# A change to a kernel

A Trainium2 kernel in Tile. Each change is traced through the code before it is run; then its result is given, and at the end why.

## The inputs

From the reference program:

~~~python
D_MODEL = 1024
BATCH = 1
SEQ = 256
DEPTH = 1
GRID_W = 64
DA_HEADS = 4
DA_HEAD_DIM = 64
DA_V_DIM = 2 * DA_HEAD_DIM
DA_WIDTH = DA_HEADS * DA_V_DIM
Q_BLOCK = 128
ROPE_THETA = 10000.0
NA_HEADS = 8
NA_HEAD_DIM = 64
NA_WIDTH = NA_HEADS * NA_HEAD_DIM
NA_KH_MAX = 8
NA_KW = 16
N_BRANCHES = 2
IN_COLS = 3 * DA_WIDTH + 3 * NA_WIDTH + N_BRANCHES * D_MODEL
IN_SPLITS = (DA_WIDTH, 2 * DA_WIDTH, 3 * DA_WIDTH,
             3 * DA_WIDTH + NA_WIDTH, 3 * DA_WIDTH + 2 * NA_WIDTH,
             3 * DA_WIDTH + 3 * NA_WIDTH)
N_EXPERTS = 32
TOP_K = 4
D_EXPERT = 1024
SWIGLU_ALPHA = 1.702
SWIGLU_LIMIT = 7.0
MOE_BLOCK = 256
LN_EPS = 1e-5
RMS_EPS = 1e-5
DEEPNORM_ALPHA = (2 * DEPTH) ** 0.25
DEEPNORM_BETA = (8 * DEPTH) ** -0.25
kernel_name = "hybrid_diffattn_natten_moe_deepnorm"
_drawn_inputs = setup_inputs
def setup_inputs(seed: int = 0) -> dict:
    key = jax.random.key(seed)
    ks = jax.random.split(key, 24)
    L = DEPTH
    f32 = jnp.float32
    def nrm(k, shape, s):
        return jax.random.normal(k, shape, f32) * s
    col_scale = jnp.concatenate([
        jnp.ones((2 * DA_WIDTH,), f32), jnp.full((DA_WIDTH,), DEEPNORM_BETA, f32),
        jnp.ones((2 * NA_WIDTH,), f32), jnp.full((NA_WIDTH,), DEEPNORM_BETA, f32),
        jnp.ones((N_BRANCHES * D_MODEL,), f32)])
    return {
        "x": nrm(ks[0], (BATCH, SEQ, D_MODEL), 1.0),
        "w_in": nrm(ks[1], (L, D_MODEL, IN_COLS), D_MODEL ** -0.5) * col_scale,
        "b_in": nrm(ks[2], (L, IN_COLS), 0.02),
        "lambda_q1": nrm(ks[3], (L, DA_HEAD_DIM), 0.1),
        "lambda_k1": nrm(ks[4], (L, DA_HEAD_DIM), 0.1),
        "lambda_q2": nrm(ks[5], (L, DA_HEAD_DIM), 0.1),
        "lambda_k2": nrm(ks[6], (L, DA_HEAD_DIM), 0.1),
        "subln_g": 1.0 + nrm(ks[7], (L, DA_V_DIM), 0.02),
        "rpb": nrm(ks[8], (L, NA_HEADS, 2 * NA_KH_MAX - 1, 2 * NA_KW - 1), 0.02),
        "w_branch_da": nrm(ks[9], (L, DA_WIDTH, D_MODEL), DA_WIDTH ** -0.5),
        "w_branch_na": nrm(ks[10], (L, NA_WIDTH, D_MODEL), NA_WIDTH ** -0.5),
        "w_out": nrm(ks[11], (L, D_MODEL, D_MODEL), D_MODEL ** -0.5) * DEEPNORM_BETA,
        "ln1_g": 1.0 + nrm(ks[12], (L, D_MODEL), 0.02),
        "ln1_b": nrm(ks[13], (L, D_MODEL), 0.02),
        "w_router": nrm(ks[14], (L, D_MODEL, N_EXPERTS), D_MODEL ** -0.5),
        "b_router": nrm(ks[15], (L, N_EXPERTS), 0.01),
        "w_mlp1": nrm(ks[16], (L, N_EXPERTS, D_MODEL, 2 * D_EXPERT), D_MODEL ** -0.5),
        "b_mlp1": nrm(ks[17], (L, N_EXPERTS, 2 * D_EXPERT), 0.02),
        "w_mlp2": nrm(ks[18], (L, N_EXPERTS, D_EXPERT, D_MODEL), D_EXPERT ** -0.5) * DEEPNORM_BETA,
        "b_mlp2": nrm(ks[19], (L, N_EXPERTS, D_MODEL), 0.02),
        "ln2_g": 1.0 + nrm(ks[20], (L, D_MODEL), 0.02),
        "ln2_b": nrm(ks[21], (L, D_MODEL), 0.02),
    }
def setup_inputs(seed=0):
    import zlib
    import numpy as np
    out = dict(_drawn_inputs(seed))
    spreads = {}
    factors = {'lambda_q1': 4.462,
     'lambda_k1': 3.372,
     'lambda_q2': 47.733,
     'subln_g': 4.156,
     'rpb': 48.772,
     'b_router': 3.014,
     'b_mlp1': 8.0,
     'b_mlp2': 6.504,
     'ln2_g': 8.718,
     'ln2_b': 8.107}
    for name, (base, spread) in spreads.items():
        noise = np.random.default_rng([zlib.crc32(name.encode()), seed]).standard_normal(out[name].shape)
        drawn = base * np.exp(spread * noise) if base else spread * noise
        out[name] = __import__('jax').numpy.asarray(drawn.astype(out[name].dtype))
    for name, factor in factors.items():
        out[name] = (out[name] * factor).astype(out[name].dtype)
    return out
~~~

## The kernel

This version passes the check below. Parts that the changes do not touch are left out, as marked.

~~~python
import math
from contextlib import ExitStack
import concourse.bass as bass
import concourse.tile as tile
from concourse import mybir
from concourse._compat import with_exitstack
from concourse.masks import make_identity
F32 = mybir.dt.float32
F32R = mybir.dt.float32r
I32 = mybir.dt.int32
AF = mybir.ActivationFunctionType
ALU = mybir.AluOpType
AX = mybir.AxisListType
T = 256
D = 1024
NE = 32
CAP = 64
RING = 11
SPL = 4
AHEAD = (4, 7)
ALPHA = 2.0 ** 0.25
LN_EPS = 1e-5
LAM_INIT = 0.8 - 0.6 * math.exp(-0.3 * 0)
LIMIT = 7.0
SIG = 1.702
NEG = -1.0e30
@with_exitstack
def block_kernel(ctx: ExitStack, tc: tile.TileContext, x, xT, w_in, cols_in, b_v, lam_v,
                 rpbx, w_da, w_na, w_out, ln1_g, ln1_b, w_router, b_router,
                 w1, b1, w2, b2, ln2_g, ln2_b, consts, out):
    nc = tc.nc
    keep = ctx.enter_context(tc.tile_pool(name="keep", bufs=1))
    ringp = ctx.enter_context(tc.tile_pool(name="ring", bufs=RING))
    splp = ctx.enter_context(tc.tile_pool(name="spl", bufs=SPL))
    big = ctx.enter_context(tc.tile_pool(name="big", bufs=1))
    pp = ctx.enter_context(tc.tile_pool(name="pp", bufs=1, space=bass.MemoryType.PSUM))
    def act(o, i, f=AF.Copy, **kw):
        return nc.scalar.activation(o, i, f, **kw)
    def tt(o, a, b, op):
        return nc.vector.tensor_tensor(out=o, in0=a, in1=b, op=op)
    def bc(src, parts=128):
        n = src.shape[-1]
        return bass.AP(tensor=src.tensor, offset=src.offset, ap=[[0, parts], [1, n]])
# ... lines 44 to 53 left out
    N1 = len(chunks)
    def m1c(e, c):
        return w1[e, c * 128:(c + 1) * 128, :].rearrange("(k p) c -> p k c", p=128), 1
    def m2c(e, c):
        return w2[e, c * 256:(c + 1) * 256, :].rearrange("(p k) c -> p k c", p=128), 2
    seq = []
    for e in range(NE + 1):
        if e < NE:
            seq += [("m1", e, c) for c in range(8)]
        if e:
            seq += [("m2", e - 1, c) for c in range(4)]
    for kind, e, c in seq:
        chunks.append((m1c if kind == "m1" else m2c)(e, c))
    NCH = len(chunks)
    ring = {}
    EXTRA = tuple(N1 + j for j in AHEAD)
    queue = [i for i in range(NCH) if i not in EXTRA]
    home = {}
    def spl_tile():
        return splp.tile([128, 2048], F32, name="ring2", tag="sp")
    def an_tile():
        return big.tile([128, 2048], F32, name="ring3", tag="an")
    def ring_tile():
        return ringp.tile([128, 2048], F32, name="ring")
    def feed(where=ring_tile, i=None, eng=nc.sync):
        if i is None:
            if not queue:
                return
            i = queue.pop(0)
        src, k = chunks[i]
        t = where()
        v = t.rearrange("p (k c) -> p k c", k=k)
        if i == 0:
            for j in range(4):
                eng.dma_start(v[:, j], src[:, j])
                load_x(j)
        elif i < 3:
            for j in range(2):
                eng.dma_start(v[:, 2 * j:2 * j + 2], src[:, 2 * j:2 * j + 2])
        else:
            eng.dma_start(v, src)
        ring[i] = t
        home[i] = where
    def refill(i):
        if i not in EXTRA:
            feed(home[i])
    parts = {}
    def split_tile():
        t = splp.tile([128, 2, 1024], F32R, name="sp", tag="sp")
        return t[:, 0], t[:, 1]
    def split(i):
        if i < N1 and (i, 0) not in parts:
            for u in range(2):
                s = ring[i][:, u * 1024:(u + 1) * 1024]
                ws = split_tile()
                act(ws[0], s)
                tt(ws[1], s, ws[0].bitcast(F32), ALU.subtract)
                k = chunks[i][1] // 2
                parts[i, u] = [w.rearrange("p (k c) -> p k c", k=k) for w in ws]
    def wsplit(i):
        k = chunks[i][1] // 2
        p = [parts.pop((i, u)) for u in range(2)]
        return [lambda r, cols=slice(None), n=n: p[r // k][n][:, r % k, cols] for n in range(2)]
    ident = keep.tile([128, 128], F32, name="ident")
    lstrict = keep.tile([128, 128], F32, name="lstrict")
    ones = keep.tile([128, 128], F32, name="ones")
    eps = keep.tile([128, 1], F32, name="eps")
    warm = keep.tile([128, 1], F32, name="warm")
    maskM = keep.tile([128, 2, NE], F32, name="maskM")
    gates = keep.tile([128, 2, NE], F32, name="gates")
    posm = keep.tile([128, 2, NE], F32, name="posm")
    most = keep.tile([1, 1], I32, name="most")
    wr = keep.tile([128, 8, NE], F32, name="wr")
    br = keep.tile([NE, 2], F32, name="br")
# ... lines 128 to 133 left out
    def preload(f, after):
        act(warm[0:1], after, f, scale=0.0, bias=eps[0:1])
    after = {}
    def at(key, f, *a):
        after.setdefault(key, []).append((f, a))
    def run_after(key):
        for f, a in after.pop(key, ()):
            f(*a)
    p1_scope = ctx.enter_context(ExitStack())
    p1 = p1_scope.enter_context(tc.tile_pool(name="p1", bufs=1))
    xTt = big.tile([128, 8, T], F32, name="xTt", tag="an")
    col = keep.tile([128, 57], F32, name="col")
    binT, gcol, g1col, b1col = col[:, 0:40], col[:, 40:41], col[:, 41:49], col[:, 49:57]
    cst = p1.tile([128, 2 * T + 64], F32, name="cst")
    cs = cst[:, 0:2 * T].rearrange("p (a t) -> p a t", a=2)
    msk = cst[:, 2 * T:]
    lamt = p1.tile([128, 4, 64], F32, name="lamt")
    def load_x(q):
        nc.sync.dma_start(xTt[:, 2 * q:2 * q + 2],
                          xT[256 * q:256 * q + 256, :].rearrange("(k p) t -> p k t", p=128))
    p = pp.tile([128, 512], F32, name="tp", bufs=1)
    for j in range(10):
        nc.tensor.matmul(p[:, 0:128], lhsT=ones, rhs=ones, start=True, stop=True)
    bv = [p1.tile([128, 1, 512], F32, name="bv", tag="nb", bufs=3) for j in range(2)]
# ... lines 158 to 166 left out
    XH = big.tile([128, 8, T], F32R, name="XH", tag="xh")
    XL = big.tile([128, 8, T], F32R, name="XL", tag="xl")
# ... lines 169 to 178 left out
    nlam = p1.tile([128, 1], F32, name="nlam")
    lt = p1.tile([128, 2, 64], F32, name="lt")
    ls = p1.tile([128, 2], F32, name="ls")
    def neg_lam():
        tt(lt[:, 0], lamt[:, 0], lamt[:, 1], ALU.mult)
        tt(lt[:, 1], lamt[:, 2], lamt[:, 3], ALU.mult)
        nc.vector.tensor_reduce(out=ls, in_=lt, axis=AX.X, op=ALU.add)
        act(ls, ls, AF.Exp)
        tt(nlam, ls[:, 1:2], ls[:, 0:1], ALU.subtract)
        nc.vector.tensor_scalar(nlam, nlam, -LAM_INIT, None, op0=ALU.add)
        nc.vector.tensor_scalar(gcol, gcol, 1.0 - LAM_INIT, None, op0=ALU.mult)
    qk_da = big.tile([128, 8, T], F32, name="qk_da", tag="qkd")
    qk_na = big.tile([128, 8, T], F32, name="qk_na", tag="qkn")
    vt = [big.tile([128, 2, 512], F32, name=f"v{j}") for j in range(2)]
    pj = {}
    def proj_t(i):
        g, s = divmod(i, 2)
        wh, wl = wsplit(i)
        if s == 0:
            pj[g] = pp.tile([128, 4, T], F32, name="pj", bufs=2)
        for k in range(4):
            kk = s * 4 + k
            for c in range(4):
                cc = slice(c * 128, (c + 1) * 128)
                for j, (a, b) in enumerate(((wh, XH), (wl, XH), (wh, XL))):
                    nc.tensor.matmul(pj[g][:, c], lhsT=a(k, cc), rhs=b[:, kk],
                                     start=(kk == 0 and j == 0 and c % 2 == 0),
                                     stop=(kk == 7 and j == 2), skip_group_check=True)
    def proj_v(i):
        g, s = divmod(i, 2)
        wh, wl = wsplit(i)
        if s == 0:
            pj[g] = pp.tile([128, 2, 512], F32, name="pj", bufs=2)
# ... lines 212 to 219 left out
    def evac_t(g, dst, f=AF.Identity):
        for c in range(4):
            act(dst[:, c], pj[g][:, c], f, bias=binT[:, 4 * g + c:4 * g + c + 1])
    def rope(dst, g):
        cb = cs[:, 0:1].to_broadcast([128, 2, T])
        for u in range(2):
            qb = p1.tile([128, 2, T], F32, name="qb", tag="pr", bufs=2)
# ... lines 227 to 229 left out
            tm = p1.tile([128, 2, T], F32, name="tm", tag="w", bufs=2)
# ... lines 231 to 236 left out
    def evac_v(g, j):
        tt(vt[j], pj[g], bv[j].to_broadcast([128, 2, 512]), ALU.add)
    SC, W, WT = {}, {}, {}
    aTsq = big.tile([128, 2, 4, T], F32, name="aTsq", tag="nh")
    aT, sq = aTsq[:, 0], aTsq[:, 1]
    PV = {}
    def da_scores(h):
        for c in range(2):
            SC[h, c] = pp.tile([128, 2, T], F32, name="sc", bufs=2)
        for q in range(2):
            for c in range(2):
                cc = slice(c * 64, (c + 1) * 64)
                nc.tensor.matmul(SC[h, c][:, q], lhsT=qk_da[cc, h, q * 128:(q + 1) * 128],
                                 rhs=qk_da[cc, 4 + h, :], start=True, stop=True)
    def da_softmax(h):
        pr = {}
        sms = {}
        for c in range(2):
            sc = SC.pop((h, c))
            sm = sms[c] = p1.tile([128, 4, 2], F32, name="sm", bufs=4)
            nc.vector.tensor_reduce(out=sm[:, 0], in_=sc, axis=AX.X, op=ALU.max)
            nc.vector.tensor_scalar(sm[:, 1], sm[:, 0], -0.125, None, op0=ALU.mult)
            pr[c] = p1.tile([128, 2, T], F32, name="pr", bufs=2)
# ... lines 260 to 263 left out
        W[h] = p1.tile([128, 2, T], F32, name="w", bufs=2)
# ... lines 265 to 269 left out
    def w_transpose(key):
        w = W.pop(key)
        tp = pp.tile([128, 2, T], F32, name="tp", bufs=1)
        for q in range(2):
            for k in range(2):
                nc.tensor.transpose(tp[:, k, q * 128:(q + 1) * 128], w[:, q, k * 128:(k + 1) * 128], ident)
        WT[key] = p1.tile([128, 2, T], F32, name="wt", bufs=2)
        act(WT[key], tp)
    def da_pv(h):
        wt = WT.pop(h)
        pv = pp.tile([128, T], F32, name="pv", bufs=1)
        for k in range(2):
            nc.tensor.matmul(pv, lhsT=vt[0][:, k, h * 128:(h + 1) * 128], rhs=wt[:, k],
                             start=(k == 0), stop=(k == 1))
        act(aT[:, h], pv)
        act(sq[:, h], aT[:, h], AF.Square)
    AA = big.tile([128, 2, 4, T], F32R, name="AA", tag="an")
    AH, AL = AA[:, 0], AA[:, 1]
    def da_norm(u):
        hh = slice(2 * u, 2 * u + 2)
        ms = pp.tile([128, 2, T], F32, name="tp", bufs=1)
        nc.tensor.matmul(ms, lhsT=ones, rhs=sq[:, hh], start=True, stop=True)
        rs = p1.tile([128, 2, T], F32, name="tm", tag="w", bufs=2)
        act(rs, ms, AF.Sqrt, scale=1.0 / 128.0, bias=eps)
        nc.vector.reciprocal(out=rs, in_=rs)
        nc.vector.scalar_tensor_tensor(out=rs, in0=aT[:, hh], scalar=gcol, in1=rs,
                                       op0=ALU.mult, op1=ALU.mult)
        act(AH[:, hh], rs)
        tt(AL[:, hh], rs, AH[:, hh].bitcast(F32), ALU.subtract)
    NB = {}
    def na_bias(h):
        NB[h] = p1.tile([128, 2, T], F32, name="nb", bufs=3)
        nc.sync.dma_start(NB[h], rpbx[h].rearrange("(q p) k -> p q k", p=128))
        v = NB[h].rearrange("p q (r c) -> p (q r) c", c=64)
        nc.gpsimd.tensor_tensor(out=v, in0=v, in1=msk[:, None, :].to_broadcast([128, 8, 64]), op=ALU.add)
    def na_scores(h):
        rr = slice((h % 2) * 64, (h % 2) * 64 + 64)
        SC["n", h] = pp.tile([128, 2, T], F32, name="sc", bufs=2)
        for q in range(2):
            nc.tensor.matmul(SC["n", h][:, q], lhsT=qk_na[rr, h // 2, q * 128:(q + 1) * 128],
                             rhs=qk_na[rr, 4 + h // 2, :], start=True, stop=True)
    def na_softmax(h):
        sc = SC.pop(("n", h))
        nb = NB.pop(h)
        s = p1.tile([128, 2, T], F32, name="pr", bufs=2)
        nc.vector.scalar_tensor_tensor(out=s, in0=sc, scalar=0.125, in1=nb, op0=ALU.mult, op1=ALU.add)
        sm = p1.tile([128, 4, 2], F32, name="sm", bufs=4)
        nc.vector.tensor_reduce(out=sm[:, 0], in_=s, axis=AX.X, op=ALU.max)
        nc.vector.tensor_scalar(sm[:, 1], sm[:, 0], -1.0, None, op0=ALU.mult)
        w = p1.tile([128, 2, T], F32, name="w", bufs=2)
# ... lines 320 to 325 left out
    NN = []
    def na_alloc():
        n = big.tile([128, 2, 4, T], F32R, name="NN", tag="nh")
        NN.extend((n[:, 0], n[:, 1]))
    def na_pv(h):
        wt = WT.pop(("n", h))
        r = (h % 2) * 64
        if h % 2 == 0:
            PV["n"] = pp.tile([128, T], F32, name="pv", bufs=1)
        pv = PV["n"]
        for k in range(2):
            nc.tensor.matmul(pv[r:r + 64], lhsT=vt[1][:, k, h * 64:(h + 1) * 64], rhs=wt[:, k],
                             start=(k == 0), stop=(k == 1), skip_group_check=True)
        if h % 2 == 1:
            act(NN[0][:, h // 2], pv)
            tt(NN[1][:, h // 2], pv, NN[0][:, h // 2].bitcast(F32), ALU.subtract)
    G = {}
    YB = {}
    MT = {}
    def gate_alloc(n):
        G[n] = big.tile([128, 8, T], F32, name="gate" + n, tag={"a": "qkd", "b": "qkn"}[n])
    def gate(n, g, half, f):
        evac_t(g, G[n][:, 4 * half:4 * half + 4], f)
    def branch(i):
# ... lines 350 to 352 left out
        y = pp.tile([128, 4, T], F32, name="pj", bufs=2)
# ... lines 354 to 361 left out
    def gate_a(half):
        y = YB[half, 0]
        for u in range(2):
            g = slice(4 * half + 2 * u, 4 * half + 2 * u + 2)
            tt(G["a"][:, g], G["a"][:, g], y[:, 2 * u:2 * u + 2], ALU.mult)
    def merge(half):
        y = YB[half, 1]
        if half == 0:
            MT["h"] = big.tile([128, 8, T], F32R, name="MH", tag="xh")
            MT["l"] = big.tile([128, 8, T], F32R, name="ML", tag="xl")
        gb = G["b"]
        for u in range(2):
            g = slice(4 * half + 2 * u, 4 * half + 2 * u + 2)
            tt(gb[:, g], gb[:, g], y[:, 2 * u:2 * u + 2], ALU.mult)
            tt(gb[:, g], gb[:, g], G["a"][:, g], ALU.add)
            act(MT["h"][:, g], gb[:, g])
            tt(MT["l"][:, g], gb[:, g], MT["h"][:, g].bitcast(F32), ALU.subtract)
    OUT = {}
    def outproj(steps):
        ws = {s: wsplit(24 + s) for s in steps}
        if 0 in steps:
            for t in range(2):
                for h in range(2):
                    nm = ("sc", "sc", "tp", "pv")[2 * t + h]
                    OUT[t, h] = pp.tile([128, 512], F32, name=nm, bufs=2 if nm == "sc" else 1)
        for t in range(2):
            tk = slice(t * 128, (t + 1) * 128)
            for h in range(2):
                hs = slice(h * 512, (h + 1) * 512)
                for s in steps:
                    wh, wl = ws[s]
                    for k in range(2):
                        kk = 2 * s + k
                        for j, (a, b) in enumerate(((MT["h"], wh), (MT["h"], wl), (MT["l"], wh))):
                            nc.tensor.matmul(OUT[t, h], lhsT=a[:, kk, tk], rhs=b(k, hs),
                                             start=(kk == 0 and j == 0), stop=(kk == 7 and j == 2),
                                             skip_group_check=True)
    late = {}
    def late_loads():
        late["x"] = big.tile([128, 2, D], F32, name="xres", tag="an")
        nc.sync.dma_start(late["x"], x.rearrange("(q p) d -> p q d", p=128))
        for nm, src in (("g", ln1_g), ("b", ln1_b)):
            late[nm] = big.tile([128, D], F32, name="ln" + nm, tag="v" + str(int(nm == "b")))
            nc.sync.dma_start(late[nm], bc(src))
    def router_loads():
        nc.sync.dma_start(wr, w_router.rearrange("(k p) e -> p k e", p=128))
        nc.sync.dma_start(br[:, 0:1], b_router.rearrange("(e o) -> e o", o=1))
    def router_fold():
        p = pp.tile([128, 512], F32, name="tp", bufs=1)
        for k in range(8):
            nc.tensor.matmul(p[:NE, 0:1], lhsT=wr[:, k], rhs=b1col[:, k:k + 1], start=(k == 0), stop=(k == 7))
        tt(br[:, 1:2], br[:, 0:1], p[:NE, 0:1], ALU.add)
        tt(wr, wr, g1col.rearrange("p (k o) -> p k o", o=1).to_broadcast([128, 8, NE]), ALU.mult)
    at(2, rope, qk_da[:, 0:4], 0)
    at(5, neg_lam)
# ... lines 417 to 448 left out
    at(23, late_loads)
    at(23, lambda: preload(AF.Sqrt, G["b"][0:1, 7, 0:1]))
    for i in range(N1):
        if i + 1 < N1:
            split(i + 1)
        if i < 20:
            (proj_v if i // 2 in (2, 5) else proj_t)(i)
        elif i < 24:
            branch(i)
        elif i < 26:
            outproj((i - 24,))
        elif i == 27:
            outproj((2, 3))
        refill(i)
        if i == N1 - 1:
            for j in range(SPL):
                feed(spl_tile)
        run_after(i)
        if i == 18:
            p1_scope.close()
            p2 = ctx.enter_context(tc.tile_pool(name="p2", bufs=1))
            extra_scope = ctx.enter_context(ExitStack())
            extra = extra_scope.enter_context(tc.tile_pool(name="extra", bufs=len(EXTRA)))
            for j in EXTRA:
                feed(lambda: extra.tile([128, 2048], F32, name="extra"), j, nc.gpsimd)
    slot = p2.tile([128, CAP], F32, name="slot")
    slotp = p2.tile([128, 1], F32, name="slotp")
    stack = p2.tile([128, NE], F32R, name="stack")
    for j in range(2):
        nc.gpsimd.iota(slotp[j * CAP:(j + 1) * CAP], pattern=[[0, 1]], base=1, channel_multiplier=1,
                       allow_small_or_imprecise_dtypes=True)
    for j in range(3):
        nc.vector.tensor_copy(stack[j * NE:(j + 1) * NE], ident[:NE, :NE])
    alid = p2.tile([128, 128], F32, name="alid")
    nc.gpsimd.iota(slot, pattern=[[1, CAP]], base=1, channel_multiplier=0,
                   allow_small_or_imprecise_dtypes=True)
    nc.gpsimd.tensor_scalar(alid, ident, ALPHA, None, op0=ALU.mult)
    order = ctx.enter_context(ExitStack())
    order.enter_context(tc.manual_schedule())
    xs1 = [big.tile([128, 2, D], F32R, name=f"x1{j}", tag=("qkd", "qkn")[j]) for j in range(2)]
    x1 = big.tile([128, 2, D], F32, name="x1", tag="nh")
    xn = late["x"]
    st = [keep.tile([128, 2, 6], F32, name="bnst", bufs=2) for t in range(2)]
    mv = [keep.tile([128, 4], F32, name="bnmv", bufs=2) for t in range(2)]
    def cut(h):
        return slice(h * 512, (h + 1) * 512)
    def residual(t, h):
        v = x1[:, t, cut(h)]
        nc.vector.scalar_tensor_tensor(out=v, in0=xn[:, t, cut(h)], scalar=ALPHA, in1=OUT[t, h],
                                       op0=ALU.mult, op1=ALU.add)
        nc.vector.bn_stats(out=st[t][:, h, :], in_=v)
    def normal(t):
        m = mv[t]
        nc.vector.bn_aggr(out=m[:, 0:2], in_=st[t])
        act(m[:, 2:3], m[:, 1:2], AF.Sqrt, bias=eps)
        nc.vector.reciprocal(out=m[:, 3:4], in_=m[:, 2:3])
        for h in range(2):
            nc.vector.tensor_scalar(xn[:, t, cut(h)], x1[:, t, cut(h)], m[:, 0:1], m[:, 3:4],
                                    op0=ALU.subtract, op1=ALU.mult)
    def affine(t, h, eng=nc.vector):
        v = x1[:, t, cut(h)]
        eng.tensor_tensor(out=v, in0=xn[:, t, cut(h)], in1=late["g"][:, cut(h)], op=ALU.mult)
        eng.tensor_tensor(out=v, in0=v, in1=late["b"][:, cut(h)], op=ALU.add)
    x1T = big.tile([128, 8, T], F32, name="x1T", tag="xh")
    lgs = {}
    def x1_high(t, h):
        act(xs1[0][:, t, cut(h)], x1[:, t, cut(h)])
    def x1_low(t, h):
        tt(xs1[1][:, t, cut(h)], x1[:, t, cut(h)], xs1[0][:, t, cut(h)].bitcast(F32), ALU.subtract)
    def turn(t):
        pt = [pp.tile([128, 4, 128], F32, name="sc", bufs=2) for u in range(2)]
        for u in range(2):
            for k in range(4):
                nc.tensor.transpose(pt[u][:, k], xn[:, t, (4 * u + k) * 128:(4 * u + k + 1) * 128], ident)
            act(x1T[:, 4 * u:4 * u + 4, t * 128:(t + 1) * 128], pt[u])
    def logits(t):
        pl = pp.tile([128, 512], F32, name="tp", bufs=1)
        for k in range(8):
            nc.tensor.matmul(pl[:NE, 0:128], lhsT=wr[:, k], rhs=x1T[:, k, t * 128:(t + 1) * 128],
                             start=(k == 0), stop=(k == 7))
        lt_ = keep.tile([NE, 128], F32, name="lgT", bufs=1)
        act(lt_, pl[:NE, 0:128], AF.Identity, bias=br[:, 1:2])
        lgs[t] = lt_
    def logits_rows(t):
        p = pp.tile([128, 512], F32, name="pv", bufs=1)
        nc.tensor.transpose(p[:, 0:NE], lgs[t], ident[:NE, :NE])
        lgs[t] = p
    def choose(t):
        pl = lgs[t][:, 0:NE]
        m8 = keep.tile([128, 8], F32, name="m8", bufs=2)
        nc.vector.max(out=m8, in_=pl)
        nm = keep.tile([128, 2], F32, name="nm", bufs=2)
        lr = keep.tile([128, NE], F32, name="lr", bufs=2)
        top = keep.tile([128, 8], F32, name="top", bufs=2)
        nc.vector.memset(top[:, 4:8], -3.0e38)
        nc.vector.tensor_copy(top[:, 0:4], m8[:, 0:4])
        nc.vector.match_replace(out=lr, in_to_replace=top, in_values=pl, imm_value=-3.4e38)
        tt(maskM[:, t], lr, pl, ALU.not_equal)
        lg = keep.tile([128, NE], F32, name="lg", bufs=2)
        nc.vector.tensor_copy(lg, pl)
        nc.vector.tensor_scalar(nm[:, 0:1], m8[:, 0:1], -1.0, None, op0=ALU.mult)
        lgs[t] = lg, nm
    PC = {}
    def count(t):
        PC[t] = pp.tile([128, 512], F32, name="sc", bufs=2)
        if t == 1:
            nc.tensor.matmul(PC[t][:, 0:NE], lhsT=ones, rhs=maskM[:, 0], start=True, stop=False)
        nc.tensor.matmul(PC[t][:, 0:NE], lhsT=lstrict, rhs=maskM[:, t], start=(t == 0), stop=True)
    def place(t):
        nc.vector.scalar_tensor_tensor(out=posm[:, t], in0=PC[t][:, 0:NE], scalar=1.0, in1=maskM[:, t],
                                       op0=ALU.add, op1=ALU.mult)
    def softmax_gates():
        for t in range(2):
            lg, nm = lgs[t]
            ex = keep.tile([128, NE], F32, name="ex", bufs=2)
            act(ex, lg, AF.Exp, bias=nm[:, 0:1])
            nc.vector.scalar_tensor_tensor(out=ex, in0=ex, scalar=1.0, in1=maskM[:, t], op0=ALU.mult,
                                           op1=ALU.mult, accum_out=nm[:, 1:2])
            nc.vector.reciprocal(out=nm[:, 1:2], in_=nm[:, 1:2])
            nc.vector.tensor_scalar(gates[:, t], ex, nm[:, 1:2], None, op0=ALU.mult)
            if t == 1:
                preload(AF.Sigmoid, ex[0:1, 0:1])
        pn = pp.tile([128, 512], F32, name="pv", bufs=1)
        for t in range(2):
            nc.tensor.matmul(pn[0:1, 0:NE], lhsT=ones[:, 0:1], rhs=maskM[:, t], start=(t == 0), stop=(t == 1))
        cmax = keep.tile([1, 1], F32, name="cmax")
        nc.vector.tensor_reduce(out=cmax, in_=pn[0:1, 0:NE], axis=AX.X, op=ALU.max)
        nc.vector.tensor_copy(most, cmax)
    P, XS, HP, HS, OP, AS, GT, GS = {}, {}, {}, {}, {}, {}, {}, {}
    def gather_alloc(g):
        P[g] = p2.tile([128, 2, 4, CAP], F32R, name="P", bufs=2)
        XS[g] = big.tile([128, 8, 4, CAP], F32, name="XS", tag=("xh", "xl")[g % 2])
    def pick(g, ts=slice(0, 2)):
        v = posm[:, ts, 4 * g:4 * g + 4].rearrange("p t (e o) -> p t e o", o=1)
        n = slot.rearrange("p (o u c) -> p o u c", o=1, u=1)
        shape = [128, v.shape[1], 4, CAP]
        return tt(P[g][:, ts], n.to_broadcast(shape), v.to_broadcast(shape), ALU.is_equal)
    def gather_mm(g, k):
        px = pp.tile([128, 4, CAP], F32, name="pv" if k % 2 else "tp", bufs=1)
        for j in range(2):
            for t in range(2):
                nc.tensor.matmul(px, lhsT=xs1[j][:, t, k * 128:(k + 1) * 128], rhs=P[g][:, t],
                                 start=(j + t == 0), stop=(j + t == 2))
        act(XS[g][:, k], px)
    rows = p2.tile([128, 512], F32R, name="rows")
    def token_rows():
        z = p2.tile([128, 2, 3, NE], F32, name="z")
        hi = z[:, :, 0].bitcast(F32R)
        nc.vector.tensor_copy(hi, gates)
        tt(z[:, :, 1], gates, z[:, :, 0], ALU.subtract)
        nc.vector.tensor_copy(z[:, :, 2], posm)
        nc.vector.memset(rows[0:64, 256:512].bitcast(F32), 0.0)
        nc.vector.memset(rows[64:96, 0:256].bitcast(F32), 0.0)
        return z
    def token_rows_turn(z):
        p = pp.tile([128, 2, 128], F32, name="pv", bufs=1)
        for t in range(2):
            nc.tensor.transpose(p[0:96, t], z[:, t].rearrange("p a e -> p (a e)"), ident)
        v = p.rearrange("p t n -> p (t n)")
        act(rows[0:64, 0:256], v[0:64])
        act(rows[64:96, 256:512], v[64:96])
    def onehot(e):
        p = pp.tile([128, 512], F32, name="pv", bufs=1)
        nc.tensor.matmul(p, lhsT=stack[0:96, e:e + 1].to_broadcast([96, 128]), rhs=rows[0:96], start=True, stop=True)
        GT[e] = p2b.tile([128, 256], F32R, name="GT", bufs=2)
        nc.vector.tensor_scalar(GT[e], p[:, 256:512], slotp[:, 0:1], None, op0=ALU.is_equal)
        GS[e] = keep.tile([128, 1], F32, name="GS", bufs=3)
        w = p2b.tile([128, 4 * CAP], F32, name="as", bufs=2)
        nc.vector.scalar_tensor_tensor(out=w, in0=GT[e].bitcast(F32), scalar=1.0, in1=p[:, 0:256], op0=ALU.mult,
                                       op1=ALU.mult, accum_out=GS[e])
    bT = []
    def bias_load():
        bT.append(big.tile([NE, 2048], F32, name="b1r", tag="xl"))
        nc.gpsimd.dma_start(bT[0], b1)
    def bias_turn():
        v = bT.pop().rearrange("e (h j p k s) -> e h s k j p", h=2, j=2, k=2, s=2)
        p = pp.tile([128, 2, 2, 2, 2, NE], F32, name="tp", bufs=1)
        for h in range(2):
            for s in range(2):
                for k in range(2):
                    for j in range(2):
                        nc.tensor.transpose(p[:, h, s, k, j], v[:, h, s, k, j], ident[:NE, :NE])
        bT.append(p2.tile([128, 2, 8, NE], F32, name="bT", bufs=1))
        act(bT[0], p.rearrange("p h s k j e -> p h (s k j) e"))
    def m1(i, e, c):
        if c == 0:
            for h in range(2):
                HP[h] = pp.tile([128, 512], F32, name="sc", bufs=2)
        for h in range(2):
            for j in range(2):
                n = h * 1024 + j * 512
                ins = nc.tensor.matmul(HP[h][j * CAP:(j + 1) * CAP], lhsT=XS[e // 4][:, c, e % 4],
                                       rhs=ring[i][:, n:n + 512], start=(c == 0), stop=(c == 7),
                                       skip_group_check=True)
        refill(i)
        if c == 7:
            HS[e] = big.tile([128, 2, 512], F32, name="hs", tag=f"v{e % 2}")
            act(HS[e][:, 0], HP[0])
            nc.vector.tensor_copy(HS[e][:, 1], HP[1])
        return ins
    def activate(e):
        AS[e] = p2b.tile([128, 4, 2, CAP], F32, name="AS", bufs=2)
        w = []
        for h in range(2):
            v = HS[e][:, h].rearrange("q (p k s) -> q s k p", k=2, s=2)
            p = pp.tile([128, 2, 2, 128], F32, name="sc", bufs=2)
            for s in range(2):
                for k in range(2):
                    nc.tensor.transpose(p[:, s, k], v[:, s, k], ident)
            gl = p2b.tile([128, 2, 4 * CAP], F32, name="gl", bufs=2)
            b = bT[0][:, h, :, e:e + 1].to_broadcast([128, 8, CAP])
# ... lines 660 to 662 left out
            s = p2b.tile([128, 4 * CAP], F32, name="as", bufs=2)
# ... lines 664 to 675 left out
    def m2(i, e, c):
        if c == 0:
            OP[e] = pp.tile([128, 512], F32, name="tp", bufs=1)
        for k in range(2):
            for j in range(2):
                n = k * 1024 + j * 512
                nc.tensor.matmul(OP[e][j * CAP:(j + 1) * CAP], lhsT=AS[e][:, c, k], rhs=ring[i][:, n:n + 512],
                                 start=(c + k == 0), stop=(c == 3 and k == 1), skip_group_check=True)
        refill(i)
        if c == 3:
            gate_o(e)
    OHL = {}
    def gate_o(e):
        oh = p2b.tile([128, 512], F32R, name="oh", bufs=1)
        ol = p2b.tile([128, 512], F32R, name="ol", bufs=1)
        act(oh, OP[e], scale=GS[e])
        nc.vector.scalar_tensor_tensor(out=ol, in0=OP[e], scalar=GS[e], in1=oh.bitcast(F32),
                                       op0=ALU.mult, op1=ALU.subtract)
        OHL[e] = oh, ol
    def combine(e):
        for w in OHL[e]:
            for t in range(2):
                for j in range(2):
                    r = slice(j * CAP, (j + 1) * CAP)
                    nc.tensor.matmul(Y[t][:, j], lhsT=GT[e][r, t * 128:(t + 1) * 128], rhs=w[r], start=False, stop=False,
                                     skip_group_check=True)
    def y_start(t, h):
        nc.tensor.matmul(Y[t][:, h], lhsT=alid, rhs=x1[:, t, cut(h)], start=True, stop=False, skip_group_check=True)
    yb = []
    def y_bias_load():
        yb.append(big.tile([64, D], F32, name="b2t", tag="v1"))
        for j in range(2):
            nc.gpsimd.dma_start(yb[0][j * NE:(j + 1) * NE], b2)
    def y_bias(h):
        bh = p2b.tile([64, 512], F32R, name="bh", tag="oh", bufs=1)
        bl = p2b.tile([64, 512], F32R, name="bl", tag="ol", bufs=1)
        act(bh, yb[0][:, cut(h)])
        tt(bl, yb[0][:, cut(h)], bh.bitcast(F32), ALU.subtract)
        for t in range(2):
            for w in bh, bl:
                nc.tensor.matmul(Y[t][:, h], lhsT=rows[0:64, t * 128:(t + 1) * 128], rhs=w, start=False, stop=False,
                                 skip_group_check=True)
    lnt = [None]
    def load_ln2():
        lnt[0] = big.tile([128, 2, D], F32, name="ln2", tag="nh")
        for j, src in enumerate((ln2_g, ln2_b)):
            nc.gpsimd.dma_start(lnt[0][0:1, j], bc(src, 1))
    def spread_ln2(j, h):
        p = pp.tile([128, 512], F32, name="pv", bufs=1)
        nc.tensor.matmul(p, lhsT=ones[0:1], rhs=lnt[0][0:1, j, cut(h)], start=True, stop=True)
        act(lnt[0][:, j, cut(h)], p)
    def row_stats(h):
        for t in range(2):
            nc.vector.bn_stats(out=st[t][:, h, :], in_=Y[t][:, h])
    for e in range(NE):
        if e:
            at(("m1", e, 2), onehot, e)
            at(("m2", e - 1, 0), activate, e)
        at(("m1", e + 2, 1) if e + 2 < NE else ("m2", e + 1, 1) if e + 1 < NE else ("m2", e, 3), combine, e)
        g = e // 4 + 1
        if g < NE // 4:
            if e % 4 == 0:
                at(("m1", e, 1), gather_alloc, g)
                at(("m1", e, 1), pick, g)
            for k in range(2):
                at(("m1", e, 5), gather_mm, g, 2 * (e % 4) + k)
    late_z = []
    def gates_late():
        preload(AF.Exp, mv[1][0:1, 2:3])
        softmax_gates()
        late_z.append(token_rows())
    at(("m1", 0, 2), gates_late)
    at(("m1", 0, 4), lambda: token_rows_turn(late_z[0]))
    at(("m1", 0, 7), onehot, 0)
    at(("m1", 0, 7), activate, 0)
    at(("m1", 0, 7), y_bias_load)
    at(("m1", 1, 4), y_bias, 0)
    at(("m1", 1, 6), y_bias, 1)
    at(("m1", NE // 2, 0), load_ln2)
    for j in range(2):
        for h in range(2):
            at(("m1", NE // 2 + 1 + j, 3 + h), spread_ln2, j, h)
    at(("m2", NE - 1, 3), row_stats, 0)
    Y = [pp.tile([128, 2, 512], F32, name="pj", bufs=2) for t in range(2)]
    residual(0, 0)
    residual(0, 1)
    normal(0)
    residual(1, 0)
    affine(0, 0)
    affine(0, 1, nc.gpsimd)
    residual(1, 1)
    bias_load()
    turn(0)
    normal(1)
    x1_high(0, 0)
    logits(0)
    y_start(0, 0)
    affine(1, 0)
    affine(1, 1, nc.gpsimd)
    turn(1)
    logits_rows(0)
    choose(0)
    x1_high(0, 1)
    y_start(0, 1)
    x1_high(1, 0)
    logits(1)
    count(0)
    feed(an_tile)
    logits_rows(1)
    x1_low(0, 0)
    gather_alloc(0)
    place(0)
    pick(0, slice(0, 1))
    bias_turn()
    choose(1)
    count(1)
    x1_low(1, 0)
    place(1)
    pick(0, slice(1, 2))
    y_start(1, 0)
    x1_high(1, 1)
    for k in range(4):
        gather_mm(0, k)
    x1_low(0, 1)
    x1_low(1, 1)
    m1(N1, *seq[0][1:])
    y_start(1, 1)
    for k in range(4, 6):
        gather_mm(0, k)
    m1(N1 + 1, *seq[1][1:])
    for k in range(6, 8):
        gather_mm(0, k)
    for j, (kind, e, c) in enumerate(seq):
        if j > 1:
            (m1 if kind == "m1" else m2)(N1 + j, e, c)
            if N1 + j == EXTRA[-1]:
                extra_scope.close()
                p2b = ctx.enter_context(tc.tile_pool(name="p2b", bufs=1))
        run_after((kind, e, c))
    order.close()
    assert not after
    def rest(e, cols):
        for j in range(2):
            pos = p2b.tile([128, 128], F32, name="rpos", tag="as", bufs=2)
            nc.gpsimd.iota(pos, pattern=[[1, 128]], base=CAP + 1 + 128 * j, channel_multiplier=0,
                           allow_small_or_imprecise_dtypes=True)
            oh = p2b.tile([128, 2, 128], F32, name="roh", tag="gl", bufs=2)
            og = p2b.tile([128, 2, 128], F32, name="rog", tag="gl", bufs=2)
            for t in range(2):
                nc.vector.tensor_scalar(oh[:, t], pos, cols[:, 0, t, 0:1], None, op0=ALU.is_equal)
                nc.vector.tensor_scalar(og[:, t], pos, cols[:, 0, t, 0:1], cols[:, 1, t, 0:1],
                                        op0=ALU.is_equal, op1=ALU.mult)
            gt = p2b.tile([128, 2, 128], F32, name="rgt", tag="GT", bufs=2)
            p = pp.tile([128, 2, 128], F32, name="pv", bufs=1)
            for t in range(2):
                nc.tensor.transpose(p[:, t], og[:, t], ident)
            act(gt, p)
            xg = big.tile([128, 8, 128], F32, name="rxg", tag="v0")
            for u in range(2):
                p = pp.tile([128, 4, 128], F32, name="sc", bufs=2)
                for k in range(4):
                    kk = 4 * u + k
                    for n in range(4):
                        v = xs1[n // 2][:, n % 2, kk * 128:(kk + 1) * 128].bitcast(F32)
                        nc.tensor.matmul(p[:, k], lhsT=v, rhs=oh[:, n % 2], start=(n == 0), stop=(n == 3))
                act(xg[:, 4 * u:4 * u + 4], p)
            aT = big.tile([128, 8, 128], F32, name="raT", tag="v1")
            def load(src, q):
                w = []
                for u in range(2):
                    w.append(ringp.tile([128, 4, 512], F32, name="rw", tag="ring"))
                    nc.sync.dma_start(w[u], src[bass.ds(e, 1), u * 512:(u + 1) * 512, q * 512:(q + 1) * 512]
                                      .rearrange("o (k p) c -> p (o k) c", p=128))
                return w
            for q in range(4):
                w = load(w1, q)
                p = pp.tile([128, 512], F32, name="tp", bufs=1)
                for k in range(8):
                    nc.tensor.matmul(p, lhsT=xg[:, k], rhs=w[k // 4][:, k % 4], start=(k == 0), stop=(k == 7))
                hb = p2b.tile([128, 256, 2], F32, name="rh", tag="oh", bufs=1)
                src = b1[bass.ds(e, 1), q * 512:(q + 1) * 512]
                nc.sync.dma_start(hb.rearrange("p a b -> p (a b)"), src.to_broadcast([128, 512]))
                tt(hb, hb, p.rearrange("p (a b) -> p a b", b=2), ALU.add)
                g = p2b.tile([128, 2, 256], F32, name="rg", tag="ol", bufs=1)
# ... lines 860 to 865 left out
                p = pp.tile([128, 2, 128], F32, name="pv", bufs=1)
# ... lines 867 to 869 left out
            for h in range(2):
                w = load(w2, h)
                p = pp.tile([128, 512], F32, name="tp", bufs=1)
                for k in range(8):
                    nc.tensor.matmul(p, lhsT=aT[:, k], rhs=w[k // 4][:, k % 4], start=(k == 0), stop=(k == 7))
                o = p2b.tile([128, 512], F32, name="ro", tag="oh", bufs=1)
# ... lines 876 to 879 left out
    with tc.If(n_most > CAP):
        cols = p2.tile([128, 2, 2, NE + 1], F32, name="rcols", tag="P", bufs=2)
        nxt = p2.tile([128, 2, 2, NE + 1], F32, name="rnext", tag="P", bufs=2)
# ... lines 883 to 891 left out
    fin = big.tile([128, 2, D], F32, name="fin", tag="qkd")
# ... lines 893 to 898 left out
    nmr = keep.tile([128, 1], F32, name="nmr")
# ... lines 900 to 947 left out
def kernel(**inputs):
# ... lines 949 to 953 left out
    for name, v in layouts(inputs).items():
        v = np.ascontiguousarray(v)
        arrays[f"in_{name}_dram"] = v
        args.append(nc.dram_tensor(f"in_{name}_dram", v.shape, mybir.dt.from_np(v.dtype),
                                   kind="ExternalInput").ap())
    o = nc.dram_tensor("out_0_dram", (T, D), F32, kind="ExternalOutput").ap()
# ... lines 960 to 964 left out
~~~

## The check

Each version is built for the chip and then run in the instruction-level simulator with its race detector on. The run must end, and the outputs must be finite and agree with the reference within bounds. A version can fail by a data race, a semaphore race, a deadlock, NaN or inf, wrong values, a read of memory that it has not written, or a refusal by the build. The simulator fills memory that was never written with NaN and refuses most reads of bytes that still belong to an earlier tile. Tile gives a tile its slot at its first write; tiles of one tag take their slots in the order in which the code first writes them, while other ready work may be reordered; a deadlock over slots is found when the kernel is built.

## Change 1, to the kernel above

~~~diff
--- before.py
+++ after.py
@@ -18,6 +18,7 @@
 RING = 11
 SPL = 4
 AHEAD = (4, 7)
+BORROW = {"xl": 3, "v": 6}
 ALPHA = 2.0 ** 0.25
 LN_EPS = 1e-5
 LAM_INIT = 0.8 - 0.6 * math.exp(-0.3 * 0)
@@ -67,12 +68,15 @@
     NCH = len(chunks)
     ring = {}
     EXTRA = tuple(N1 + j for j in AHEAD)
-    queue = [i for i in range(NCH) if i not in EXTRA]
+    ONCE = EXTRA + tuple(N1 + j for j in BORROW.values())
+    queue = [i for i in range(NCH) if i not in ONCE]
     home = {}
     def spl_tile():
         return splp.tile([128, 2048], F32, name="ring2", tag="sp")
-    def an_tile():
-        return big.tile([128, 2048], F32, name="ring3", tag="an")
+    def big_tile(tag):
+        return lambda: big.tile([128, 2048], F32, name="ring3", tag=tag)
+    def borrow(tag):
+        feed(big_tile(tag), N1 + BORROW[tag])
     def ring_tile():
         return ringp.tile([128, 2048], F32, name="ring")
     def feed(where=ring_tile, i=None, eng=nc.sync):
@@ -95,7 +99,7 @@
         ring[i] = t
         home[i] = where
     def refill(i):
-        if i not in EXTRA:
+        if i not in ONCE:
             feed(home[i])
     parts = {}
     def split_tile():
@@ -189,7 +193,8 @@
         nc.vector.tensor_scalar(gcol, gcol, 1.0 - LAM_INIT, None, op0=ALU.mult)
     qk_da = big.tile([128, 8, T], F32, name="qk_da", tag="qkd")
     qk_na = big.tile([128, 8, T], F32, name="qk_na", tag="qkn")
-    vt = [big.tile([128, 2, 512], F32, name=f"v{j}") for j in range(2)]
+    vv = big.tile([128, 2, 2, 512], F32, name="vv", tag="v")
+    vt = [vv[:, j] for j in range(2)]
     pj = {}
     def proj_t(i):
         g, s = divmod(i, 2)
@@ -400,8 +405,9 @@
     def late_loads():
         late["x"] = big.tile([128, 2, D], F32, name="xres", tag="an")
         nc.sync.dma_start(late["x"], x.rearrange("(q p) d -> p q d", p=128))
-        for nm, src in (("g", ln1_g), ("b", ln1_b)):
-            late[nm] = big.tile([128, D], F32, name="ln" + nm, tag="v" + str(int(nm == "b")))
+        gb = big.tile([128, 2, D], F32, name="lngb", tag="v")
+        for j, (nm, src) in enumerate((("g", ln1_g), ("b", ln1_b))):
+            late[nm] = gb[:, j]
             nc.sync.dma_start(late[nm], bc(src))
     def router_loads():
         nc.sync.dma_start(wr, w_router.rearrange("(k p) e -> p k e", p=128))
@@ -460,9 +466,12 @@
         elif i == 27:
             outproj((2, 3))
         refill(i)
+        if i == 23:
+            feed(big_tile("nh"))
         if i == N1 - 1:
             for j in range(SPL):
                 feed(spl_tile)
+            borrow("xl")
         run_after(i)
         if i == 18:
             p1_scope.close()
@@ -486,7 +495,7 @@
     order = ctx.enter_context(ExitStack())
     order.enter_context(tc.manual_schedule())
     xs1 = [big.tile([128, 2, D], F32R, name=f"x1{j}", tag=("qkd", "qkn")[j]) for j in range(2)]
-    x1 = big.tile([128, 2, D], F32, name="x1", tag="nh")
+    x1 = xs1[1].bitcast(F32)
     xn = late["x"]
     st = [keep.tile([128, 2, 6], F32, name="bnst", bufs=2) for t in range(2)]
     mv = [keep.tile([128, 4], F32, name="bnmv", bufs=2) for t in range(2)]
@@ -618,18 +627,21 @@
                                        op1=ALU.mult, accum_out=GS[e])
     bT = []
     def bias_load():
-        bT.append(big.tile([NE, 2048], F32, name="b1r", tag="xl"))
-        nc.gpsimd.dma_start(bT[0], b1)
+        bT.append(p2.tile([128, 512], F32, name="b1r", tag="P", bufs=2))
+        nc.gpsimd.dma_start(bT[0], b1.rearrange("e (q n) -> (e q) n", q=4))
     def bias_turn():
-        v = bT.pop().rearrange("e (h j p k s) -> e h s k j p", h=2, j=2, k=2, s=2)
-        p = pp.tile([128, 2, 2, 2, 2, NE], F32, name="tp", bufs=1)
+        v = bT.pop().rearrange("r (p k s) -> r s k p", k=2, s=2)
+        p = pp.tile([128, 2, 2, NE, 2, 2], F32, name="tp", bufs=1)
+        for s in range(2):
+            for k in range(2):
+                nc.tensor.transpose(p[:, s, k].rearrange("p e h j -> p (e h j)"), v[:, s, k], ident)
+        bT.append(p2.tile([128, 2, 4, 2, NE], F32, name="bT", bufs=1))
+        v = p.rearrange("p s k e h j -> p (s k) e h j")
         for h in range(2):
-            for s in range(2):
-                for k in range(2):
-                    for j in range(2):
-                        nc.tensor.transpose(p[:, h, s, k, j], v[:, h, s, k, j], ident[:NE, :NE])
-        bT.append(p2.tile([128, 2, 8, NE], F32, name="bT", bufs=1))
-        act(bT[0], p.rearrange("p h s k j e -> p h (s k j) e"))
+            for j in range(2):
+                act(bT[0][:, h, :, j], v[:, :, :, h, j])
+        bT[0] = bT[0].rearrange("p h a j e -> p h (a j) e")
+    hs = []
     def m1(i, e, c):
         if c == 0:
             for h in range(2):
@@ -642,7 +654,9 @@
                                        skip_group_check=True)
         refill(i)
         if c == 7:
-            HS[e] = big.tile([128, 2, 512], F32, name="hs", tag=f"v{e % 2}")
+            if not hs:
+                hs.append(big.tile([128, 2, 2, 512], F32, name="hs", tag="v"))
+            HS[e] = hs[0][:, e % 2]
             act(HS[e][:, 0], HP[0])
             nc.vector.tensor_copy(HS[e][:, 1], HP[1])
         return ins
@@ -703,21 +717,22 @@
         nc.tensor.matmul(Y[t][:, h], lhsT=alid, rhs=x1[:, t, cut(h)], start=True, stop=False, skip_group_check=True)
     yb = []
     def y_bias_load():
-        yb.append(big.tile([64, D], F32, name="b2t", tag="v1"))
-        for j in range(2):
-            nc.gpsimd.dma_start(yb[0][j * NE:(j + 1) * NE], b2)
+        for h in range(2):
+            yb.append(p2b.tile([64, 512], F32, name="b2t", tag="gl", bufs=2))
+            for j in range(2):
+                nc.gpsimd.dma_start(yb[h][j * NE:(j + 1) * NE], b2[:, cut(h)])
     def y_bias(h):
         bh = p2b.tile([64, 512], F32R, name="bh", tag="oh", bufs=1)
         bl = p2b.tile([64, 512], F32R, name="bl", tag="ol", bufs=1)
-        act(bh, yb[0][:, cut(h)])
-        tt(bl, yb[0][:, cut(h)], bh.bitcast(F32), ALU.subtract)
+        act(bh, yb[h])
+        tt(bl, yb[h], bh.bitcast(F32), ALU.subtract)
         for t in range(2):
             for w in bh, bl:
                 nc.tensor.matmul(Y[t][:, h], lhsT=rows[0:64, t * 128:(t + 1) * 128], rhs=w, start=False, stop=False,
                                  skip_group_check=True)
     lnt = [None]
     def load_ln2():
-        lnt[0] = big.tile([128, 2, D], F32, name="ln2", tag="nh")
+        lnt[0] = big.tile([128, 2, D], F32, name="ln2", tag="qkn")
         for j, src in enumerate((ln2_g, ln2_b)):
             nc.gpsimd.dma_start(lnt[0][0:1, j], bc(src, 1))
     def spread_ln2(j, h):
@@ -735,10 +750,10 @@
         g = e // 4 + 1
         if g < NE // 4:
             if e % 4 == 0:
-                at(("m1", e, 1), gather_alloc, g)
-                at(("m1", e, 1), pick, g)
+                at(("m1", e, 4), gather_alloc, g)
+                at(("m1", e, 4), pick, g)
             for k in range(2):
-                at(("m1", e, 5), gather_mm, g, 2 * (e % 4) + k)
+                at(("m1", e, 5 if e else 7), gather_mm, g, 2 * (e % 4) + k)
     late_z = []
     def gates_late():
         preload(AF.Exp, mv[1][0:1, 2:3])
@@ -748,15 +763,16 @@
     at(("m1", 0, 4), lambda: token_rows_turn(late_z[0]))
     at(("m1", 0, 7), onehot, 0)
     at(("m1", 0, 7), activate, 0)
-    at(("m1", 0, 7), y_bias_load)
-    at(("m1", 1, 4), y_bias, 0)
-    at(("m1", 1, 6), y_bias, 1)
-    at(("m1", NE // 2, 0), load_ln2)
+    at(("m1", 8, 3), y_bias_load)
+    at(("m1", 8, 4), y_bias, 0)
+    at(("m1", 8, 6), y_bias, 1)
+    at(("m1", NE - 4, 7), load_ln2)
     for j in range(2):
         for h in range(2):
-            at(("m1", NE // 2 + 1 + j, 3 + h), spread_ln2, j, h)
+            at(("m1", NE - 3 + j, 3 + h), spread_ln2, j, h)
     at(("m2", NE - 1, 3), row_stats, 0)
     Y = [pp.tile([128, 2, 512], F32, name="pj", bufs=2) for t in range(2)]
+    bias_load()
     residual(0, 0)
     residual(0, 1)
     normal(0)
@@ -764,7 +780,6 @@
     affine(0, 0)
     affine(0, 1, nc.gpsimd)
     residual(1, 1)
-    bias_load()
     turn(0)
     normal(1)
     x1_high(0, 0)
@@ -780,26 +795,27 @@
     x1_high(1, 0)
     logits(1)
     count(0)
-    feed(an_tile)
+    feed(big_tile("an"))
+    borrow("v")
     logits_rows(1)
     x1_low(0, 0)
+    bias_turn()
+    choose(1)
+    y_start(1, 0)
     gather_alloc(0)
     place(0)
     pick(0, slice(0, 1))
-    bias_turn()
-    choose(1)
     count(1)
+    x1_high(1, 1)
     x1_low(1, 0)
     place(1)
     pick(0, slice(1, 2))
-    y_start(1, 0)
-    x1_high(1, 1)
+    y_start(1, 1)
     for k in range(4):
         gather_mm(0, k)
     x1_low(0, 1)
     x1_low(1, 1)
     m1(N1, *seq[0][1:])
-    y_start(1, 1)
     for k in range(4, 6):
         gather_mm(0, k)
     m1(N1 + 1, *seq[1][1:])
@@ -830,7 +846,8 @@
             for t in range(2):
                 nc.tensor.transpose(p[:, t], og[:, t], ident)
             act(gt, p)
-            xg = big.tile([128, 8, 128], F32, name="rxg", tag="v0")
+            xga = big.tile([128, 2, 8, 128], F32, name="rxg", tag="v")
+            xg = xga[:, 0]
             for u in range(2):
                 p = pp.tile([128, 4, 128], F32, name="sc", bufs=2)
                 for k in range(4):
@@ -839,7 +856,7 @@
                         v = xs1[n // 2][:, n % 2, kk * 128:(kk + 1) * 128].bitcast(F32)
                         nc.tensor.matmul(p[:, k], lhsT=v, rhs=oh[:, n % 2], start=(n == 0), stop=(n == 3))
                 act(xg[:, 4 * u:4 * u + 4], p)
-            aT = big.tile([128, 8, 128], F32, name="raT", tag="v1")
+            aT = xga[:, 1]
             def load(src, q):
                 w = []
                 for u in range(2):
~~~

### Trace

**Step 1. Hunks in order.**
- `BORROW`, `ONCE`: chunks j=3 and j=6 leave `queue`.
- `big_tile(tag)`, `borrow(tag)`: ring tiles in pool `big` under any tag. `refill` skips `ONCE`.
- `vv`: one 8 KiB tile, tag "v", replaces "v0" and "v1".
- `lngb`: LN1 gain and bias in one tile, tag "v".
- Main loop: `feed(big_tile("nh"))` at i=23, `borrow("xl")` at the end.
- `x1 = xs1[1].bitcast(F32)`: x1 shares the "qkn" tile and leaves "nh".
- `bias_load`/`bias_turn`: b1 as [128,512] under tag "P", four 128x128 transposes.
- `hs`: one persistent tile, tag "v".
- `y_bias_load`: two halves under "gl", moved to expert 8.
- `load_ln2`: tag "nh" becomes "qkn", moved to ("m1", 28, 7).
- `gather_alloc`/`pick` move to c=4. Expert 0's `gather_mm` moves to c=7.
- Prologue order changes. `rest` takes both buffers from one "v" tile.

**Step 2. Are all chunks fed before use?** `outproj` uses 24+s for s up to 3, so N1=28. The queue after 27 is j=0,1,2,5,8,9,10,11... The lines of the first feeds are left out; with one feed per ring slot, 11 chunks start. Refills 0..23 bring 35, ending at j=10, and the "nh" feed takes j=11. Refills 24..27 take j=12..15, the four "sp" feeds j=16..19, "an" j=20. Each later queue chunk refills its own home. j=3 comes from `borrow("xl")`, j=6 from `borrow("v")`, j=4 and 7 from `EXTRA`. Nothing is missing or fed twice.

**Step 3. Tag "nh".** Order: `aTsq`, `NN`, then ring3 tiles. The feed stands after `branch(23)`, the last branch call. Every later tile there is made by `refill(i)`, after the matmuls on `ring[i]`. `load_ln2` no longer uses the tag, so the ring can keep it.

**Step 4. Tag "xl".** XL, ML, chunk j=3, then XS[1]. ML is last read by `outproj((2, 3))` at i=27, before the borrow. `at(("m1", e, 5 if e else 7), gather_mm, ...)` first writes XS[1] after m1(0,7), while j=3 is read at m1(0,3). The old c=5 would also have been late enough.

**Step 5. Tag "v".** vv, lngb, chunk j=6, hs, rxg. `affine(1, 1, nc.gpsimd)`, the last reader of `late["b"]`, precedes `borrow("v")`. hs is first written after m1(0,7), and j=6 is read at m1(0,6). Does the shared hs overwrite live data? Expert e writes half e%2; `activate(e - 2)` ran earlier in the code, and overlap tracking orders the accesses. For e=31, half 1 was last used by expert 29, so this holds too.

**Step 6. bias_turn indices.** b1 row e, column q*512+n becomes partition 4e+q with q=2h+j. Within it n=4p+2k+s. The transpose gives p[:, s, k] free index 4e+2h+j, matching `"p e h j -> p (e h j)"`. The copies put it at [h, (s k), j, e], and `(a j)` merges with strides 64 and 32 to the old (s k j) order. The PSUM tile is 2*2*128 words = 2 KiB, one bank. ident is 128x128 for 128 input partitions. Values are unchanged.

**Step 7. Tag "P".** b1r is 2 KiB, P[g] is 2*4*64*4 = 2 KiB, two slots. b1r and P[0] take them; P[1] at m1(0,4) follows `bias_turn`. P[2] at m1(4,4) follows the gathers of group 0. No cycle arises.

**Step 8. x1 in place of its own low part.** x1_low(t,h) destroys x1[t,h], so x1_high and y_start for that piece must precede it. (0,0): high, y_start, low. (1,0): high, `y_start(1, 0)`, low. (0,1): high and y_start well before. (1,1): `x1_high(1, 1)`, `y_start(1, 1)`, then low. gather_mm(0,0..3) reads only columns 0..511, whose low parts are already written. Elementwise subtraction onto its own input is same-index. The order is right. The F32 view of an F32R tile as a write target resembles `rows[...].bitcast(F32)`; the later F32R reads follow the writes of x1_low.

**Step 9. y_bias.** b2 halves are [64,512], 2 KiB, as is gl (2*256 words). Loaded at m1(8,3), used at (8,4) and (8,6). activate(7) ran at m2(6,0), activate(8) comes at m2(7,0), after m1(8,7). oh/ol of expert 6 are read by combine(6) at m1(8,1). gate_o(7) comes later. p2b exists since j=7. This closes.

**Step 10. Tag "qkn" and ln2.** Order: qk_na, gate b, `x11` (= xs1[1]), then ln2. The pool has `bufs=1`. Who reads xs1[1] last? The main path's gathers end at g=7: e=27, c=5. `load_ln2` is at ("m1", 28, 7), so for the main path the slot is free. But `rest` holds:
`for n in range(4): v = xs1[n // 2][:, n % 2, kk * 128:(kk + 1) * 128].bitcast(F32)`.
For n=2 and 3 this is xs1[1]. `rest` is defined after the expert loop; its call lines are among those left out in the `tc.If(n_most > CAP)` block, where `rcols` is prepared, and its `cols` argument matches. Even when the branch is not taken at run time, its instructions are built. Before the change ln2 took "nh", from the old x1, which no printed line of `rest` reads, and xs1[1] kept "qkn".

**Step 11. What happens to that slot?** A tile is released only after all its accessors. The release of xs1[1] therefore depends on matmuls inside the If. ln2's first write, `nc.gpsimd.dma_start(lnt[0][0:1, j], bc(src, 1))`, needs the slot, under `manual_schedule`, before those matmuls. `spread_ln2` at m1(29,3) needs ln2, and the remaining PE stream stands behind it, ahead of `rest`. So the load waits for the release, the release for the rest matmuls, and these for code behind the load. With one slot there is no way around. Could it instead read overwritten bytes? That needs an early release, which the accessor-based release excludes.

**Step 12. fin.** `fin` takes "qkd" after the If, where xs1[0] has had its last reader. This contrasts with ln2, which is taken ahead of the If.

**Step 13. Weighing.** Feeding, borrowed slots, in-place x1 and the bias layout close. The "qkn" cycle does not: it is independent of data and schedule, and would be met while the kernel is built. The unseen part is only the call of `rest`. The forecast is a deadlock over the slot of tag "qkn".

Verdict before the run: it deadlocks (chance of passing: 6 in 100).

### Result

The version deadlocked.

~~~text
DeadlockException: Deadlock detected!
Tile ln2_6167 (needed by I-6168, InstDMACopy from kernel.py::737) is waiting for a slot of tag 'qkn' of pool 'big' (bufs=1); all of that tag's slots are held by x11_2100.
Tile ring_6274 (needed by I-6275, InstDMACopy from kernel.py::98) is waiting for a slot of tag 'ring' (without tag= or offset=, a tile's tag is its name) of pool 'ring' (bufs=11); all of that tag's slots are held by ring_6094, ring_6106, ring_6112, ring_6139, ring_6145, ring_6151, ring_6157, ring_6232, ring_6238, ring_6252, ring_6265.
If the tiles on a line above must be live at the same time, raise bufs= for their tag or give some of them another tag.
  line 977, in kernel: with tile.TileContext(nc) as tc:
~~~

## Trying a fix

Steps 10 and 11 found this fault: `ln2_6167` is refused the one "qkn" slot that `x11_2100`, `xs1[1]`, keeps for `rest`; the wait of `ring_6274` likely follows from it. Tag "xh" supplies 8 KiB: `XS[6]` is last read at m1(27,7).

~~~diff
--- before.py
+++ after.py
@@ -733,5 +733,5 @@
     lnt = [None]
     def load_ln2():
-        lnt[0] = big.tile([128, 2, D], F32, name="ln2", tag="qkn")
+        lnt[0] = big.tile([128, 2, D], F32, name="ln2", tag="xh")
         for j, src in enumerate((ln2_g, ln2_b)):
             nc.gpsimd.dma_start(lnt[0][0:1, j], bc(src, 1))
~~~

`XS[6]` is the last even group, and the load at ("m1", 28, 7) follows all its matmuls, so "xh" is free without `rest`; "xl" would still hold `XS[7]`. Both tiles take 8 KiB, so the pool does not grow. The "nh" ring and in-place `x1` stay. The risk is a left-out final line that takes "xh" before the last use of `ln2`, or a fault in the If block or the values that the deadlock hid. Both seem unlikely. Chance of passing: 85 in 100.

The patched version was refused by the build.

~~~text
DOES NOT COMPILE: [INTERNAL_ERROR] [NCC_INLA001] Unhandled exception with message: === BIR verification failed ===
Reason: Instruction output is consumed by FP32r matmult I-2249 but is not rounded to FP32r
Instruction: I-2111
Opcode: TensorScalarPtr
Instruction Source: (TensorScalarPtr: I-2111)Source Kernel "kernel:"File "kernel.py",line 506
Output index: 0
Argument AP:
Access Pattern: [[2048,128],[1,512]]
Offset: 0
Memory Location: {x11_2100}@SB<0,177696>(128x8192)#Internal DebugInfo: <x11_2100||[128, 2, 1024]>
[cut]
~~~

### A second try, on top of the first

The deadlock is gone; the build now refuses a fault that it hid. I-2111, a TensorScalarPtr at line 506, writes 512 F32 values at offset 0 of `x11_2100`: that is `residual(0, 0)` through `x1 = xs1[1].bitcast(F32)`, the line of the change that set this off. FP32r matmul I-2249 reads the tile, and only `gather_mm` with j=1 does so as F32R. `x1_low` rounds those bytes in between, yet the verifier still counts the unrounded writer. The rest of the message is cut. The writes of `affine` have the same fault. Rounding them would lose the low part, and a separate `x1` needs another 8 KiB. So the low-part matmul has to read F32, as `rest` already does, with `P[g]` viewed alike. That keeps the sharing.

~~~diff
--- before.py
+++ after.py
@@ -597,6 +597,8 @@
         for j in range(2):
             for t in range(2):
-                nc.tensor.matmul(px, lhsT=xs1[j][:, t, k * 128:(k + 1) * 128], rhs=P[g][:, t],
-                                 start=(j + t == 0), stop=(j + t == 2))
+                a, b = xs1[j][:, t, k * 128:(k + 1) * 128], P[g][:, t]
+                if j == 1:
+                    a, b = a.bitcast(F32), b.bitcast(F32)
+                nc.tensor.matmul(px, lhsT=a, rhs=b, start=(j + t == 0), stop=(j + t == 2))
         act(XS[g][:, k], px)
     rows = p2.tile([128, 512], F32R, name="rows")
~~~

No printed FP32r matmul reads `xs1[1]` any longer, so its F32 writers need no rounding. The selection matrix holds only zeros and ones, so the gathered low parts keep their values. F32 and F32R matmuls already share one accumulation in `Y`, through `y_start` and `combine`. Slots and byte counts stay as they were. The remaining risk is a further refusal behind the cut message, or a fault that shows only when the version runs. Chance of passing: 85 in 100.

The patched version passed the check.

The first patch removed the deadlock and the second the refusal; the check passes, and the patched version was not run on a chip. Together they cure both: ln2 no longer waits for `rest`, and the low parts enter an F32 matmul. It gives up F32R there; the in-place `x1` stays. "has to read F32" overstates: `x1` could also stay on "nh" with the ring feed delayed, which was not run.

## Why change 1 failed

Two rules decide the case. A tile frees its slot only after all its accessors, those in a block under `tc.If` included, so in a single-slot tag no later tile may be needed ahead of them. That is the builder's release rule, and the first message bears it out. Before the change ln2 took "nh" from an x1 that no printed line of `rest` reads, and `xs1[1]` kept "qkn" alone.

The second rule is the build's check of F32R operands: in this kernel, apart from the memsets of 0.0 in `rows`, a tile that an F32R matmul consumes must be written rounded, and a later rounded write over the same bytes does not excuse an earlier F32 one. The second message bears it out. Before the change the two kinds of write went to two tiles: x1 was F32 and met only F32 matmuls in the printed lines, and `x1_low` was the only printed writer of `xs1[1]`, as F32R.

On a chip. The build stops while the instructions are being ordered, so no program exists and nothing reaches a chip.

On a chip. The build stops while the instructions are being ordered, so no program exists and nothing reaches a chip.

The trace in hindsight. The forecast was right, and steps 10 and 11 decided it.

Step 8 stopped short. Its order of `x1_high`, `y_start` and `x1_low` holds, but it let the F32 view of an F32R tile pass because `rows[...].bitcast(F32)` is written too. That write is a memset of 0.0, which the build accepts; the F32 result of `residual` in a tile read by an F32R matmul it refuses. So step 13 is wrong to count the in-place x1 among the parts that close.

Step 10 assumed where `rest` is called, from left-out lines; the held slot agrees. Step 2 assumed 11 first feeds, also left out. Step 11 did not foresee the 'ring' line.

The patched version passed with the "v", "xl" and "nh" borrowings, the bias layout and the in-place x1 in it. No run tested any of them alone.

To carry over. When a tile is moved onto a tag with a single slot, list every access to the previous holder through the end of the code, including fallback blocks under `tc.If`. An access built after the new tile's first write closes a slot cycle if it must come after work that needs the new tile, whether by a data dependence, by the queue order of a manual schedule or, as here, by the two in turn. When a tile is reused in place under another dtype view, check its earlier writers against the dtype in which matmuls read it.
